# A change to a kernel

A Trainium2 kernel in Tile. Each change is traced through the code before it is run; then its result is given, and at the end why.

## The inputs

From the reference program:

~~~python
D_MODEL = 2048
BATCH = 1
SEQ = 256
DEPTH = 1
HEAD_DIM = 128
DIL_GROUPS = ((128, 1), (512, 4), (2048, 16))
HEADS_PER_DIL_GROUP = 4
N_HEADS_A = HEADS_PER_DIL_GROUP * len(DIL_GROUPS)
N_HEADS_B = 4
WIDTH_A = N_HEADS_A * HEAD_DIM
WIDTH_B = N_HEADS_B * HEAD_DIM
A_OUT = HEADS_PER_DIL_GROUP * HEAD_DIM
D_IN = 3 * WIDTH_A + 3 * WIDTH_B + 2 * D_MODEL
D_FF = 5632
CONV_WIDTH = 3
PLE_DIM = 256
BLOCK = 128
RMS_EPS = 1e-6
ALIBI_MAX = 8.0
kernel_name = 'hybrid_dilated_stickbreak_convffn'
_drawn_inputs = setup_inputs
def setup_inputs(seed: int = 0) -> dict:
    key = jax.random.key(seed)
    ks = jax.random.split(key, 20)
    f32 = jnp.float32
    def nrm(k, shape, scale):
        return jax.random.normal(k, shape, f32) * scale
    def gain(k):
        return 1.0 + 0.05 * jax.random.normal(k, (DEPTH, D_MODEL), f32)
    return {
        'x': nrm(ks[0], (BATCH, SEQ, D_MODEL), 1.0),
        'p': nrm(ks[1], (DEPTH, BATCH, SEQ, PLE_DIM), 1.0),
        'g_mix_pre': gain(ks[2]),
        'w_in': nrm(ks[3], (DEPTH, D_MODEL, D_IN), D_MODEL ** -0.5),
        'w_branch_a': nrm(ks[4], (DEPTH, A_OUT, D_MODEL), A_OUT ** -0.5),
        'w_branch_b': nrm(ks[5], (DEPTH, WIDTH_B, D_MODEL), WIDTH_B ** -0.5),
        'w_out': nrm(ks[6], (DEPTH, D_MODEL, D_MODEL), D_MODEL ** -0.5),
        'g_mix_post': gain(ks[7]),
        'g_ffn_pre': gain(ks[8]),
        'w_up': nrm(ks[9], (DEPTH, D_MODEL, 2 * D_FF), D_MODEL ** -0.5),
        'conv_w': nrm(ks[10], (DEPTH, CONV_WIDTH, 2 * D_FF), CONV_WIDTH ** -0.5),
        'conv_b': nrm(ks[11], (DEPTH, 2 * D_FF), 0.01),
        'w_down': nrm(ks[12], (DEPTH, D_FF, D_MODEL), D_FF ** -0.5),
        'g_ffn_post': gain(ks[13]),
        'w_ple_in': nrm(ks[14], (DEPTH, PLE_DIM, D_MODEL), PLE_DIM ** -0.5),
        'w_ple_gate': nrm(ks[15], (DEPTH, D_MODEL, D_MODEL), D_MODEL ** -0.5),
    }
def setup_inputs(seed=0):
    import zlib
    import numpy as np
    out = dict(_drawn_inputs(seed))
    spreads = {}
    factors = {'conv_b': 7.201}
    for name, (base, spread) in spreads.items():
        noise = np.random.default_rng([zlib.crc32(name.encode()), seed]).standard_normal(out[name].shape)
        drawn = base * np.exp(spread * noise) if base else spread * noise
        out[name] = __import__('jax').numpy.asarray(drawn.astype(out[name].dtype))
    for name, factor in factors.items():
        out[name] = (out[name] * factor).astype(out[name].dtype)
    return out
~~~

## The kernel

This version passes the check below. Parts that the changes do not touch are left out, as marked.

~~~python
import math
from contextlib import ExitStack
import concourse.bass as bass
import concourse.tile as tile
from concourse import mybir
from concourse._compat import with_exitstack
F32 = mybir.dt.float32
F32R = mybir.dt.float32r
AF = mybir.ActivationFunctionType
OP = mybir.AluOpType
PSUM = bass.MemoryType.PSUM
T = 256
D = 2048
KT = D // 128
DH = 128
NS = 4
NFF = 44
NQ = 4
QT = NFF // NQ
WA, WB = 12, 4
EPS = 1e-6
# ... lines 22 to 25 left out
FIRST = 4
HEAD = 7
EARLY = 8
# ... lines 29 to 34 stand in the diff
STEPS = [(11, 15)] + [(1, 3, 3, 11, 11, 15)] * 3
PACE = {1: (1, 1, 2, 2), 2: (2,), 3: (2,)}
def _plan():
# ... lines 38 to 43 stand in the diff
        return ("w_in", q0[kind][0] + c * NS + s if c < 3 else q0[kind][1] + s)
    for s in range(NS):
        qk = [head(kind, s, c) for kind in "qk" for c in range(4)]
        if s == 0:
            add("first", qk[:HEAD], KT, single)
        for c in range(HEAD if s == 0 else 0, 8):
            add(("qk", s, c), [qk[c]], KT)
        add(("v", s), [head("v", s, c) for c in range(4)], KT, single)
    o = 3 * (WA + WB)
    for j in range(0, KT, 4):
        gates = [[("w_in", o + kind * KT + n) for n in range(j, j + 4)] for kind in range(2)]
        if j == 0:
# ... lines 56 to 85 stand in the diff
    _, cols, runs = group
    if isinstance(runs[0], tuple):
# ... lines 88 to 94 stand in the diff
    wraw = ctx.enter_context(tc.tile_pool(name="wraw", bufs=NRAW))
    wsp = ctx.enter_context(tc.tile_pool(name="wsp", bufs=NSPL))
    tmp = ctx.enter_context(tc.tile_pool(name="tmp", bufs=1))
    ctx.enter_context(tc.manual_schedule())
    def f(ap):
        return ap.bitcast(F32)
    def scope(name, **kw):
# ... lines 102 to 123 stand in the diff
        if i in sums:
            r = stream[sums[i][0]] if sums[i][1] else None
        gone.append(gone[-1] if r is None or i in sums_of else r + 1)
    assert place[NE] == NE
# ... lines 128 to 133 stand in the diff
    first_block, lent = 0, []
# ... lines 135 to 141 stand in the diff
            k = KT // 2 + 4 * n
            hi[i], lo[i] = (acts[:, k + j:k + j + 2].rearrange("p a b -> p (a b)") for j in (0, 2))
    def reach(i):
        room = int(at["look"]) + 1
        while i < NI and (room > 0 or i in lent):
# ... lines 147 to 149 left out
    def high(i, a=0, b=1024, src=None):
# ... lines 151 to 153 left out
        if i in sums:
            for n, x in enumerate(weight_sums(i)):
                ACT.activation(hi[i][:, n * 512:(n + 1) * 512], x, AF.Copy)
            return
        if i in part:
            b = 512
        ACT.activation(hi[i][:, a:b], raw[i][:, a:b] if src is None else src, AF.Copy)
# ... lines 161 to 189 stand in the diff
        DVE.tensor_tensor(lo[i][:, a:b], raw[i][:, a:b] if src is None else src, f(hi[i][:, a:b]), OP.subtract)
    waiting, jobs, mps = [], [], {}
    def defer(*stages):
        waiting.append(list(stages))
    def due():
        if waiting:
            jobs.append(waiting.pop(0))
# ... lines 197 to 199 left out
    def lows(upto):
        while at["low"] < upto:
            low(at["low"])
            at["low"] += 1
        while at["load"] in place and at["load"] < gone[at["low"]] + NRAW:
            load(place[at["load"]])
            at["load"] += 1
    def tick(i):
        now = due()
        for act, _ in now:
            act and act()
        before = at["high"]
# ... lines 212 to 216 left out
        late = len(waiting) > 2
        for _, dve in now:
# ... lines 219 to 221 left out
        for _, dve in now:
            late or dve and dve()
    def flush():
        while waiting or jobs:
# ... lines 226 to 230 left out
    def block(n=1):
        b = at["block"]
        at["block"] = b + n
        i, c = divmod(b, 8)
        if c == 0:
            tick(i)
        return hi[i][:, c * 128:(c + n) * 128], lo[i][:, c * 128:(c + n) * 128]
    def item():
        h, l = block(8)
        return [(h[:, n:n + 512], l[:, n:n + 512]) for n in (0, 512)]
    plan = iter(_plan())
    def group(key):
        g = next(plan)
        assert g[0] == key, (g[0], key)
        k0, k1 = g[2][0][0], g[2][-1][-1]
        return [(c, k - k0, k == k0, k == k1) for c, k in _order(g)]
    def mul(ps, rhs, first, last, turned=False):
        wh, wl = block()
        if turned:
            PE.matmul(ps[:, :T], wl, rhs[:, :T], start=False, stop=False, skip_group_check=True)
        PE.matmul(ps, wh, rhs, start=first, stop=last, skip_group_check=True)
        if not turned:
            PE.matmul(ps[:, :T], wl, rhs[:, :T], start=False, stop=last, skip_group_check=True)
    held = []
    def mul_first(pss, c, rhs, first=True, late=0):
        ps, (wh, wl) = pss[c], block()
# ... lines 257 to 259 left out
        while c == len(pss) - 1 and len(held) > late:
            ps, wh, rhs = held.pop(0)
            PE.matmul(ps[:, T:], wh, rhs[:, T:], start=False, stop=False, skip_group_check=True)
    def mul1(ps, rhs, first, last):
        wh, wl = block()
        PE.matmul(ps, wh, rhs[:, :T], start=first, stop=False, skip_group_check=True)
        PE.matmul(ps, wh, rhs[:, T:], start=False, stop=False, skip_group_check=True)
        PE.matmul(ps, wl, rhs[:, :T], start=False, stop=last, skip_group_check=True)
    def mul3(ps, rhs, first=False):
        wh, wl = block()
# ... lines 270 to 272 left out
    banks = {"of": [], "n": 0}
    def bank():
        pool, bufs = banks["of"][banks["n"] % len(banks["of"])]
        banks["n"] += 1
        return pool.tile([128, 2 * T], F32, name="mm", bufs=bufs)
# ... lines 278 to 285 stand in the diff
                mul(ps, src[:, k], first, last, n == turned)
        return ps
    def both(ps, then):
        t1 = []
        def act():
            t1.append(tmp.tile([128, T], F32, name="t1", bufs=2))
            ACT.activation(t1[0], ps[:, T:], AF.Copy)
        def sum_to(out):
            DVE.tensor_tensor(out, ps[:, :T], t1[0], OP.add)
            return out
        return act, lambda: then(sum_to)
    def temp(name="s", bufs=4):
        return tmp.tile([128, T], F32, name=name, bufs=bufs)
    eps32 = keep.tile([128, 32], F32, name="epsb")
    epsb = eps32[:, :1]
    gh = keep.tile([128, 4 * KT + KT * T], F32, name="gh")
    g, h = gh[:, :4 * KT], gh[:, 4 * KT:].rearrange("p (k t) -> p k t", k=KT)
    u = keep.tile([128, KT, 2 * T], F32R, name="u", tag="u")
    yT = keep.tile([128, 2 * NS, 2 * T], F32R, name="yT", tag="acc")
    sq = keep.tile([128, 2, T], F32, name="sq")
    pTs = keep.tile([128, 2, 2 * T], F32R, name="pTs")
    ones = keep.tile([128, 128], F32R, name="ones")
    R = keep.tile([128, T], F32, name="R")
    cw = keep.tile([128, 2 * NFF, 4], F32, name="cw")
    Rc = keep.tile([128, 16], F32, name="Rc")
    def stats(t):
        return keep.tile([128, 8], F32, name=f"st{t}")
    for t in range(2):
        stats(t)
    def gain(n, k):
        return g[:, n * KT + k:n * KT + k + 1]
    def usplit(dst, k, src, gn=None, low=True):
        ACT.activation(dst[:, k, :T], src, AF.Copy, scale=1.0 if gn is None else gn)
        if low:
            ulow(dst, k, src, gn)
    def ulow(dst, k, src, gn=None):
        if gn is None:
            DVE.tensor_tensor(dst[:, k, T:], src, f(dst[:, k, :T]), OP.subtract)
        else:
            DVE.scalar_tensor_tensor(dst[:, k, T:], src, gn, f(dst[:, k, :T]), op0=OP.mult, op1=OP.subtract)
    def square(src):
        s2 = temp("t", 3)
        ACT.activation(s2, src, AF.Square)
        return s2
    def squares(src, k):
        if k < 2:
            return lambda: ACT.activation(sq[:, k], src[:, k], AF.Square), None
        s2 = []
        return (lambda: s2.append(square(src[:, k])),
                lambda: DVE.tensor_tensor(sq[:, k % 2], sq[:, k % 2], s2[0], OP.add))
    def squares2(src, ks):
        s2 = []
        def act():
            for k in ks:
                s2.append(sq if k == 0 else tmp.tile([128, 2, T], F32, name="s2", bufs=2))
                ACT.activation(s2[-1], src[:, k:k + 2], AF.Square)
        def dve():
            for k, t in zip(ks, s2):
                if k:
                    DVE.tensor_tensor(sq, sq, t, OP.add)
        return act, dve
    def rstd(ps):
        ln = tmp.tile([128, T], F32, name="ln")
        ACT.activation(ln, ps[:, :T], AF.Ln, scale=1.0 / D, bias=epsb)
        ms = tmp.tile([128, T], F32, name="ms")
        DVE.tensor_scalar(ms, ps[:, :T], 1.0 / D, EPS, op0=OP.mult, op1=OP.add)
        y = tmp.tile([128, T], F32, name="y")
        ACT.activation(y, ln, AF.Exp, scale=-0.5)
        DVE.scalar_tensor_tensor(ln, y, -0.5, y, op0=OP.mult, op1=OP.mult)
        DVE.tensor_tensor(ms, ms, ln, OP.mult)
        DVE.scalar_tensor_tensor(R, ms, 1.5, y, op0=OP.add, op1=OP.mult)
    def halves():
        sp = tmp.tile([128, 2 * T], F32R, name="sp", tag="s2", bufs=2)
# ... lines 359 to 362 left out
    def total(ps, sp):
        for n in range(2):
            PE.matmul(ps[:, :T], ones, sp[:, n * T:(n + 1) * T], start=n == 0, stop=n == 1)
        rstd(ps)
    Rq = tmp.tile([128, T], F32, name="Rq", tag="ms")
    H = T // 2
# ... lines 369 to 371 left out
    G = 4 * KT
# ... lines 373 to 399 left out
    pm1 = ctx.enter_context(tc.tile_pool(name="pm1", bufs=1, space=PSUM))
    pat_sc, pat = scope("pat", space=PSUM)
    banks["of"] = [(pm1, 4)]
    pss = [bank() for _ in range(4)]
# ... lines 404 to 407 left out
        for _ in range(n):
# ... lines 409 to 418 left out
        for n, (i, a, b, src) in enumerate(pieces(k)):
# ... lines 420 to 435 left out
    sp, w0 = None, []
    for c, k, first, last in todo:
# ... lines 438 to 469 left out
        def then(sum_to):
            st, r = (Q, Rq) if c < 4 else (K, R)
            n = "q" if c < 4 else "k"
            if c % 4 == 0:
                st[s] = (ab.tile([128, 4, T], F32, name=n), ab.tile([128, 2, 640 if c < 4 else 896], F32R, name=n + "s"))
            DVE.tensor_tensor(st[s][0][:, c % 4], sum_to(temp()), r, OP.mult)
# ... lines 476 to 488 left out
    for c, ps in enumerate(pss):
# ... lines 490 to 494 left out
    pr = bank()
# ... lines 496 to 523 left out
        (q, qs), (k, ks) = Q[s], K[s]
# ... lines 525 to 547 left out
        ps = pat.tile([128, 512], F32, name="z")
# ... lines 549 to 554 left out
        ACT.activation(l1, l1, AF.Exp, scale=-1.0)
        ACT.activation(l1, l1, AF.Ln, bias=1.0)
        DVE.scalar_tensor_tensor(l1, z, 0.0, l1, op0=OP.max, op1=OP.add)
# ... lines 558 to 578 left out
        pt = [ab.tile([128, 2, 768], F32R, name="pt0"), ab.tile([128, 384], F32, name="pt1")]
# ... lines 580 to 626 left out
        for _ in v_units(s):
            att_step()
    gates = {}
    pt = [temp("t", 3) for _ in range(2)]
    for k in range(2):
        nc.sync.dma_start(pt[k], pT[:, k])
        defer((None, None), (None, None), (lambda k=k: usplit(pTs, k, pt[k], low=False), lambda k=k: ulow(pTs, k, pt[k])))
    def by_token(key, ps, src, at=()):
        assert next(plan)[0] == key
        nk = src.shape[1]
# ... lines 637 to 649 left out
    def times(o, ps, then=None):
        def dve():
            for t in range(2):
                DVE.tensor_tensor(o[:, t], o[:, t], ps[t], OP.mult)
                then and DVE.tensor_tensor(o[:, t], o[:, t], then[:, t], OP.add)
        defer((None, dve))
    def turn_merged(j, o):
        ps = [bank() for _ in range(2)]
# ... lines 658 to 669 left out
    idt = tmp.tile([128, 128], F32, name="idt", tag="ga", bufs=3)
# ... lines 671 to 677 left out
    def combine(p):
        ks, y = (p, p + 8), []
# ... lines 680 to 683 left out
        def dve():
            x = y[0]
            DVE.scalar_tensor_tensor(x[:, S3], h[:, ks[0], H:], gain(0, ks[0]), rho, op0=OP.mult, op1=OP.mult)
            DVE.scalar_tensor_tensor(x[:, A22], h[:, ks[1], H:], gain(0, ks[1]), rho, op0=OP.mult, op1=OP.mult)
            DVE.tensor_tensor(x[:, S1], x[:, S3], x[:, A22], OP.subtract)
            DVE.tensor_tensor(x[:, S2], x[:, S1], x[:, 5], OP.subtract)
            DVE.tensor_tensor(x[:, S3], x[:, 5], x[:, S3], OP.subtract)
            DVE.tensor_tensor(x[:, S4], x[:, S2], x[:, S4], OP.add)
            p == PAIRS - 1 and add_ahead(*range(2, PAIRS))
        def split(low):
            for n in range(5):
                if not low:
                    if not halves_of:
                        tag, bufs = spare.pop(0)
                        x = tmp.tile([128, 2, 1 + (tag == "s2"), 128], F32R, name="sp", tag=tag, bufs=bufs)
# ... lines 699 to 703 left out
        comb.append([])
        defer((act, dve), (lambda: split(False), lambda: split(True)))
    def three_wide(ps, x, w, first=False, last=False):
        for n, (i, j) in enumerate(((0, 0), (0, 1), (1, 0))):
            PE.matmul(ps, x[i], w[j], start=first and n == 0, stop=last and n == 2, skip_group_check=True)
# ... lines 709 to 715 stand in the diff
            c = [[x[:, 0], x[:, 1]] for x in comb[p]]
            first, last = p == 0, p == PAIRS - 1
            w11, w22 = item()
            three_wide(P1, tokens(p, 0), w11, first, last)
            if last:
# ... lines 721 to 723 left out
            q, t3 = item()
            three_wide(P5, c[S1], q, first, last)
            three_wide(P7, c[S3], t3, first, last)
            t2, t4 = item()
            three_wide(P6, c[S2], t2, first, last)
            three_wide(P4, c[A22], t4, first, last)
            w21, _ = item()
# ... lines 731 to 733 left out
        def add_to(to, ps, t, x, op=OP.add):
# ... lines 735 to 743 left out
        ks = _plain()
        for k in ks:
            w2 = item()
# ... lines 747 to 751 left out
        def ends():
            for n, o in enumerate((ga, gb)):
                for t in range(2):
                    add_to(o[:, t], c[t, n], t, o[:, t])
# ... lines 756 to 758 left out
    for j in range(0, KT, 4):
        if j:
            ga, gb = gate_groups(j, merged)
        else:
            for kind in ("ga", "gb"):
                ps = [bank() for _ in range(2)]
                for _ in by_token((kind, j), ps, u, (2, 2) if kind == "ga" else ()):
                    att_step()
                if kind == "ga":
                    while stages:
                        att_step()
# ... lines 770 to 776 stand in the diff
                    mg = mp.tile([128, KT, 2 * T], F32R, name="mg")
                    ga = gate("ga", ps)
                    rho = tmp.tile([128, H], F32, name="rho", tag="y")
                    DVE.reciprocal(rho, R[:, :H])
                    DVE.tensor_tensor(rho, rho, R[:, H:], OP.mult)
# ... lines 782 to 786 left out
        for kind, src in (("ba", yT[:, :NS]), ("bb", yT[:, NS:])):
# ... lines 788 to 795 left out
    u2 = keep.tile([128, KT, 2 * T], F32R, name="u2", tag="u")
    lend(0, u2)
    ACT.preload_act_table_set(LNEXP)
    mix = keep.tile([128, KT, T], F32, name="mix", tag="acc")
    def several(key, n, src, turned=(), even=0, at=None, mid=None):
        pss = [bank() for _ in range(n)]
        for i, (c, k, first, last) in enumerate(group(key)):
            if i == at:
                mid()
            if i < even:
                mul3(pss[c], src[:, k], first)
            else:
                mul(pss[c], src[:, k], first, last, i in turned)
        return pss
    def out_evac(j, ps):
        defer(both(ps, lambda sum_to: sum_to(mix[:, j])), squares(mix, j), scaled(mix, j, 1))
    def scaled(src, j, gi):
        return lambda: ACT.activation(src[:, j], src[:, j], AF.Copy, scale=gain(gi, j)), None
    def square_sum(last):
        DVE.tensor_tensor(sq[:, 0], sq[:, 0], sq[:, 1], OP.add)
        s2 = square(last)
        DVE.tensor_tensor(sq[:, 0], sq[:, 0], s2, OP.add)
    for j, ps in enumerate(several("out", 3, mg, (9, 14), 8, 12, lambda: turn_merged(*merged))):
        out_evac(j, ps)
    for j in range(3, KT - 1):
        if j < 7:
            inputs(4 * j - 12, 4 * j - 8)
        out_evac(j, mm(("out", j), mg))
    ps = mm(("out", KT - 1), mg, mul1)
    lows(at["high"])
    flush()
    square_sum(ps[:, :T])
# ... lines 828 to 846 stand in the diff
                ts[n] = tmp.tile([128, 2, T], F32, name="ts", tag="s2", bufs=2)
            k = 2 * n
            by = R if b - a == 1 else R.unsqueeze(1).to_broadcast([128, 2, T])
            to = (ts[n][:, a], src[:, k + a]) if b - a == 1 else (ts[n], src[:, k:k + 2])
            DVE.tensor_tensor(*to, by, OP.mult)
        def add(n, a=0, b=2):
            k = 2 * n
            if b - a == 1:
                DVE.tensor_tensor(h[:, k + a], h[:, k + a], ts[n][:, a], OP.add)
            else:
                DVE.tensor_tensor(h[:, k:k + 2], h[:, k:k + 2], ts[n], OP.add)
            for k in range(k + a, k + b):
                usplit(dst, k, h[:, k], gn[k], low=False)
# ... lines 860 to 866 stand in the diff
            at["high"] += 1
        keep_e(0)
        ahead()
        SINGLE = 4
        for c in range(2):
            scale(0, c, c + 1)
            add(0, c, c + 1)
        scale(1)
        rest(0)
# ... lines 876 to 882 stand in the diff
                    if n < KT // 2:
                        rest(2 * n)
                        n + 1 < KT // 2 and add(n + 1)
                        rest(2 * n + 1)
                        n + 2 < KT // 2 and scale(n + 2)
                if 1 < k < 5:
                    keep_e(k - 1)
                if k in (5, 9, 15):
                    ahead()
            if k < SINGLE:
                mul_first(pss, c, dst[:, k], first, FIRST if k < SINGLE - 1 else 0)
                continue
# ... lines 895 to 908 stand in the diff
        t = n // 2 % QT
        a = conv[n - n % 2]
        act_sum, dve_sum = both(ps, lambda sum_to: DVE.tensor_tensor(c[:, 2:], sum_to(temp()), R, OP.mult))
        def act2():
# ... lines 913 to 915 left out
        def dve2():
            DVE.scalar_tensor_tensor(y, c[:, 1:T + 1], cw[:, n, 1:2], y, op0=OP.mult, op1=OP.add)
            DVE.scalar_tensor_tensor(y, c[:, 0:T], cw[:, n, 0:1], y, op0=OP.mult, op1=OP.add)
            if n % 2:
# ... lines 920 to 987 stand in the diff
    a = {}
    cols = lambda t: np.ascontiguousarray(t.T.reshape(-1, 128, t.shape[0]).transpose(1, 0, 2))
    a["pT"] = cols(p[0, 0])
# ... lines 991 to 996 stand in the diff
    nh = 12
    slopes = np.exp2(-8.0 * np.arange(1, nh + 1, dtype=np.float32) / nh).astype(np.float32)
    dist = np.arange(T)[:, None] - np.arange(T)[None, :]
    bias = np.zeros((NS, 128, 1152), np.float32)
    for s in range(NS):
        parts = []
# ... lines 1003 to 1007 left out
        bias[s] = np.concatenate(parts, 1)
# ... lines 1009 to 1020 left out
    first = w[:n].transpose(1, 0, 2).reshape(128, EARLY, HEAD * 128)
    x0 = cols(x[0])[:, :EARLY]
    a["head"] = np.ascontiguousarray(np.concatenate(
# ... lines 1024 to 1030 stand in the diff
    from concourse.bass_utils import run_bass_kernel_spmd
    arrays = _arrays(**{k: np.asarray(v) for k, v in inputs.items()})
    nc = bacc.Bacc("TRN2", target_bir_lowering=False, num_devices=1, dynamic_dma_scratch_size=1024)
    args = [nc.dram_tensor(f"in_{n}", arrays[n].shape, F32, kind="ExternalInput").ap() for n in _ORDER]
    o = nc.dram_tensor("out_0", _OUT, F32, kind="ExternalOutput").ap()
    with tile.TileContext(nc) as tc:
# ... lines 1037 to 1040 stand in the diff
~~~

## The check

Each version is built for the chip and then run in the instruction-level simulator with its race detector on. The run must end, and the outputs must be finite and agree with the reference within bounds. A version can fail by a data race, a semaphore race, a deadlock, NaN or inf, wrong values, a read of memory that it has not written, or a refusal by the build. The simulator fills memory that was never written with NaN and refuses most reads of bytes that still belong to an earlier tile. Tile gives a tile its slot at its first write; tiles of one tag take their slots in the order in which the code first writes them, while other ready work may be reordered; a deadlock over slots is found when the kernel is built.

## Change 1, to the kernel above

~~~diff
--- before.py
+++ after.py
@@ -29,6 +29,8 @@
 WARM = 8
 LATE = 2
 PAIRS = 4
+DROWS = 8
+DSUM = (0, 3)
 SETTLE = dict(even=8, turned=9)
 TURNED = {("qk", s, 1): 3 for s in (2, 3)}
 TURNED |= {("qk", 1, c): n for c, n in ((0, 1), (1, 2), (2, 2), (3, 2), (4, 3))}
@@ -38,6 +40,10 @@
     plan = []
     def add(key, cols, nk, runs=None):
         plan.append((key, cols, runs or [list(range(nk))]))
+    def paired(pairs):
+        return [(4 * half + c, k) for a, b in pairs for half, k in ((0, a), (1, b), (0, b), (1, a)) for c in range(4)]
+    def whole(ks):
+        return [(c, k) for k in ks for c in range(8)]
     single = [[k] for k in range(KT)]
     q0 = {"q": (0, 3 * WA), "k": (WA, 3 * WA + WB), "v": (2 * WA, 3 * WA + 2 * WB)}
     def head(kind, s, c):
@@ -56,30 +62,40 @@
             add(("ga", j), gates[0], KT, single)
             add(("gb", j), gates[1], KT, single)
         else:
-            order = [(4 * kind + c, k) for p in range(PAIRS) for kind, k in ((0, p), (1, p + 8), (0, p + 8), (1, p))
-                     for c in range(4)]
-            order += [(c, k) for k in _plain() for c in range(8)]
+            order = paired([(p, p + 8) for p in range(PAIRS)]) + whole(_plain())
             plan.append((("gates", j), gates[0] + gates[1], order))
         add(("ba", j), [("w_branch_a", n) for n in range(j, j + 4)], NS, single[:NS])
         add(("bb", j), [("w_branch_b", n) for n in range(j, j + 4)], NS, single[:NS])
     add("out", [("w_out", j) for j in range(3)], KT, [list(range(KT - 4))] + single[KT - 4:])
     for j in range(3, KT):
         add(("out", j), [("w_out", j)], KT)
-    add(("e", 0), [("w_ple_in", j) for j in range(8)], 2)
+    e = [[("w_ple_in", j) for j in range(c, c + 4)] for c in range(0, KT, 4)]
+    for c in range(2):
+        add(("e", c), e[c], 2, single[:2])
     up = [("w_up", half * NFF + n) for n in range(NFF) for half in range(2)]
     add("up", up[:FIRST], KT, single)
     for q in range(NQ):
         for n in range(max(FIRST, q * 2 * QT), (q + 1) * 2 * QT):
             add(("up", n), [up[n]], KT)
         rows = list(range(q * QT, (q + 1) * QT))
-        add(("down", q), [("w_down", j) for j in range(3)], 0, [rows[:-2], rows[-2:-1], rows[-1:]])
-        for j in range(3, KT):
-            add(("down", q, j), [("w_down", j)], 0, [rows])
-    add(("e", 1), [("w_ple_in", j) for j in range(8, 16)], 2)
-    add("pg", [("w_ple_gate", j) for j in range(FIRST)], KT, single)
-    for j in range(FIRST, KT):
-        add(("pg", j), [("w_ple_gate", j)], KT)
+        down = [("w_down", j) for j in range(KT)]
+        plan.append((("pairs", "down", q), down[:8],
+                     paired([(rows[r], rows[r + 1]) for r in range(0, DROWS, 2)]) + whole(rows[DROWS:])))
+        for c in (8, 12):
+            add(("down", q, c), down[c:c + 4], 0, [[r] for r in rows])
+    for c in range(2, 4):
+        add(("e", c), e[c], 2, single[:2])
+    pg = [("w_ple_gate", j) for j in range(KT)]
+    add(("pg", 0), pg[:4], KT, single)
+    plan.append((("pairs", "pg"), pg[4:12],
+                 whole(range(2 * PAIRS, KT)) + paired([(2 * p, 2 * p + 1) for p in range(PAIRS)])))
+    add(("pg", 12), pg[12:], KT, single)
     return plan
+def _pairs(group):
+    key = group[0]
+    if key[0] == "gates" or key[:2] == ("pairs", "pg"):
+        return PAIRS
+    return DROWS // 2 if key[0] == "pairs" else 0
 def _plain():
     return [k for k in range(KT) if k % 8 >= PAIRS]
 def _order(group):
@@ -88,7 +104,7 @@
         return runs
     return [(c, k) for run in runs for c in range(len(cols)) for k in run]
 @with_exitstack
-def hybrid_block_kernel(ctx: ExitStack, tc: tile.TileContext, head, gx, pT, convp, bias, masks, w, out):
+def hybrid_block_kernel(ctx: ExitStack, tc: tile.TileContext, head, gx, pT, convp, bias, masks, gains, w, out):
     nc = tc.nc
     PE, DVE, ACT = nc.tensor, nc.vector, nc.scalar
     keep = ctx.enter_context(tc.tile_pool(name="keep", bufs=1))
@@ -102,22 +118,28 @@
         st = ExitStack()
         return st, st.enter_context(tc.tile_pool(name=name, bufs=1, reuse_waits="tile", **kw))
     NE = EARLY * HEAD // 8
-    stream, used, sums_of = [], 0, {}
+    stream, used, sums_of, early_sums = [], 0, {}, []
     for g in _plan():
-        if g[0][0] == "gates":
+        if _pairs(g):
             assert used % 8 == 0
-            while len(stream) < used // 8 + 2 * len(sums_of):
+            before = KT - 2 * PAIRS if g[0][:2] == ("pairs", "pg") else 0
+            while len(stream) < used // 8 + before + 2 * len(sums_of):
                 stream.append(len(stream) - 2 * len(sums_of))
-            for _ in range(PAIRS):
+            for p in range(_pairs(g)):
                 i, r = len(stream), len(stream) - 2 * len(sums_of)
                 stream += [r, None, None, r + 1]
                 sums_of[i] = i + 3
+                if g[0][0] == "pairs" and p in DSUM:
+                    early_sums.append(i)
         used += len(_order(g))
     while len(stream) < used // 8 + 2 * len(sums_of):
         stream.append(len(stream) - 2 * len(sums_of))
     NI = len(stream)
     sums = {i + 1 + n: (i, n) for i in sums_of for n in range(2)}
     part = {b for b in sums_of.values()}
+    gate_sums = sorted(sums_of)[:3 * PAIRS]
+    by_dma = {*gate_sums, *early_sums}
+    half_raw = {sums_of[i] for i in by_dma}
     place = {r: i for i, r in enumerate(stream) if r is not None}
     gone = [0]
     for i, r in enumerate(stream):
@@ -128,6 +150,8 @@
     raw, hi, lo = {}, {}, {}
     at = {"load": 0, "high": 0, "low": 0, "block": 0, "look": 0, "grow": 0, "hold": False}
     def load(i, a=0, b=1024):
+        if i in half_raw:
+            b = 512
         if i not in raw:
             raw[i] = wraw.tile([128, 1024], F32, name="raw")
         nc.sync.dma_start(raw[i][:, a:b], w[stream[i] - NE][:, a:b])
@@ -135,7 +159,7 @@
     for g in _plan():
         if g[0][0] == "e":
             assert first_block % 8 == 0
-            lent += [place[first_block // 8], place[first_block // 8 + 1]]
+            lent.append(place[first_block // 8])
         first_block += len(_order(g))
     def lend(half, acts):
         for n, i in enumerate(lent[2 * half:2 * half + 2]):
@@ -161,29 +185,43 @@
     def weight_sums(i):
         a, n = sums[i]
         w0, w1 = raw[a], raw[sums_of[a]]
-        if n == 1:
-            x = mps["mp"].tile([128, 2, 512], F32, name="wsum")
-            raw[i] = [x[:, 0], x[:, 1]]
-            DVE.tensor_tensor(x[:, 0], raw[a + 1][0], w0[:, 512:], OP.add)
-            DVE.tensor_tensor(x[:, 1], x[:, 0], w1[:, :512], OP.add)
+        if i not in raw:
+            if n == 0 or a in by_dma:
+                x = mps["mp"].tile([128, 2, 512], F32, name="wsum")
+                raw[i] = [x[:, 0], x[:, 1]]
+            else:
+                lows(i)
+                raw[i] = raw[a + 1]
+            x = raw[i]
+            if n == 0:
+                DVE.tensor_tensor(x[0], w0[:, :512], w1[:, 512:], OP.add)
+                DVE.tensor_tensor(x[1], w0[:, 512:], w1[:, 512:], OP.add)
+            else:
+                DVE.tensor_tensor(x[0], raw[a + 1][0], w0[:, 512:], OP.add)
+                DVE.tensor_tensor(x[1], x[0], w1[:, :512], OP.add)
         return raw[i]
     def add_ahead(*ms):
-        firsts = sorted(sums_of)
         for m in ms:
-            if m < len(firsts):
-                i, k = firsts[m], (4, 12, 0, 8)[m % PAIRS]
-                to = gh[:, G + k * T:G + (k + 4) * T]
-                nc.sync.dma_start(to, w[stream[i] - NE])
-                for c in (0, 512):
-                    nc.gpsimd.dma_start(to[:, c:c + 512], w[stream[i] + 1 - NE][:, 512:], accum_op=OP.add)
-                raw[i + 1] = [to[:, :512], to[:, 512:]]
+            if m < len(gate_sums):
+                k = (4, 12, 0, 8)[m % PAIRS]
+                sum_to(gate_sums[m], gh[:, G + k * T:G + (k + 4) * T])
+    def sum_to(i, to):
+        nc.sync.dma_start(to, w[stream[i] - NE])
+        for c in (0, 512):
+            nc.gpsimd.dma_start(to[:, c:c + 512], w[stream[i] + 1 - NE][:, 512:], accum_op=OP.add)
+        raw[i + 1] = [to[:, :512], to[:, 512:]]
+    def sum_early():
+        if early_sums:
+            sum_to(early_sums.pop(0), mps["mp"].tile([128, 1024], F32, name="tsum"))
     def low(i, a=0, b=1024, src=None):
         if i in sums:
             for n, x in enumerate(raw[i]):
                 to = slice(n * 512, (n + 1) * 512)
                 DVE.tensor_tensor(lo[i][:, to], x, f(hi[i][:, to]), OP.subtract)
-            if sums[i][1]:
-                add_ahead(sorted(sums_of).index(sums[i][0]) + PAIRS)
+            if sums[i][1] and sums[i][0] in gate_sums:
+                add_ahead(gate_sums.index(sums[i][0]) + PAIRS)
+            elif sums[i][1] and sums[i][0] in by_dma:
+                sum_early()
             return
         if i in part:
             b = 512
@@ -278,8 +316,8 @@
     def mm(key, src, fn=mul, ps=None, even=0, turned=None, mid=None):
         ps = bank() if ps is None else ps
         for n, (_, k, first, last) in enumerate(group(key)):
-            if n == 3 and mid:
-                mid()
+            if mid and n in mid:
+                mid[n]()
             if fn is mul1 or n < even:
                 mul1(ps[:, :T], src[:, k], first, last and fn is mul1)
             else:
@@ -709,7 +747,7 @@
     def gate_groups(j, merged):
         assert next(plan)[0] == ("gates", j)
         P1, P5, P7, P6, P4, P2 = (bank() for _ in range(6))
-        P3 = pm.tile([128, 2 * T], F32, name="sum")
+        P3 = pm.tile([128, 2 * T], F32, name="sum", tag="mm", bufs=4)
         def tokens(k, t):
             return [u[:, k, i * T + t * H:i * T + (t + 1) * H] for i in range(2)]
         for p in range(PAIRS):
@@ -770,7 +808,7 @@
                     at_sc.close()
                     pat_sc.close()
                     pm_sc, pm = scope("pm", space=PSUM)
-                    banks["of"] = [(pm1, 4), (pm, 3)] * 3 + [(pm1, 4)]
+                    banks["of"] = [(pm1, 4), (pm, 4)] * 3 + [(pm1, 4)]
                     banks["n"] = 0
                     mg_sc, mp = scope("mp")
                     mps["mp"] = mp
@@ -828,19 +866,27 @@
     DVE.tensor_scalar(mix[:, KT - 1], ps[:, :T], gain(1, KT - 1), None, op0=OP.mult)
     mg_sc.close()
     fp_sc, fp = scope("fp")
-    def turn(half, edst, src, gnext, dst, nxt):
+    def e_cols(half, after):
+        pse, n = [], 0
+        for c in range(2):
+            assert next(plan)[0] == ("e", 2 * half + c)
+            pse += [bank() for _ in range(2)]
+            for k in range(2):
+                wh, wl = block(4)
+                for t in range(2):
+                    three_wide(pse[2 * c + t], cut(pTs, k, t), (wh, wl), k == 0, k == 1)
+                    n += 1
+                    after(n)
+        return pse
+    def cut(src, k, t):
+        return [src[:, k, i * T + t * H:i * T + (t + 1) * H] for i in range(2)]
+    def turn(edst, src, dst):
         at["hold"] = True
-        pr = pm.tile([128, 2 * T], F32, name="sum")
-        pse = []
-        for i, (n, k, first, last) in enumerate(group(("e", half))):
-            if n % 2 == 0 and first:
-                pse.append(bank())
-            mul1(pse[-1][:, n % 2 * T:(n % 2 + 1) * T], pTs[:, k], first and n % 2 == 0, last)
-            if i == 3 + half:
-                PE.matmul(pr[:, :T], f(ones), sq[:, 0], start=True, stop=True)
+        pr = pm.tile([128, 2 * T], F32, name="sum", tag="mm", bufs=4)
+        pse = e_cols(0, lambda n: n == 2 and PE.matmul(pr[:, :T], f(ones), sq[:, 0], start=True, stop=True))
         rstd(pr)
         pss = [bank() for _ in range(FIRST)]
-        gn = [None if gnext is None else gain(gnext, k) for k in range(KT)]
+        gn = [gain(2, k) for k in range(KT)]
         ts = {}
         def scale(n, a=0, b=2):
             if a == 0:
@@ -860,7 +906,8 @@
         def rest(k):
             ulow(dst, k, h[:, k], gn[k])
         def keep_e(n):
-            ACT.activation(edst[:, 2 * n:2 * n + 2].rearrange("p a b -> p (a b)"), pse[n], AF.Copy)
+            c, t = divmod(n, 2)
+            ACT.activation(edst[:, t, c * 512:(c + 1) * 512], pse[n], AF.Copy)
         def ahead():
             lows(at["high"])
             high(at["high"])
@@ -876,7 +923,7 @@
         add(1)
         rest(1)
         scale(2)
-        for c, k, first, last in group(nxt):
+        for c, k, first, last in group("up"):
             if c == 0:
                 if k % 2 == 0:
                     n = k // 2 + 1
@@ -895,14 +942,35 @@
             mul(pss[c], dst[:, k], first, last, (c, k) == (1, SINGLE))
         at["hold"], at["look"], at["grow"] = False, 2, 1
         return pss
-    e0 = fp.tile([128, 8, T], F32, name="e0")
-    pss = turn(0, e0, mix, 2, u2, "up")
-    ff = keep.tile([128, KT, T], F32, name="ff", tag="acc")
+    hx = fp.tile([128, 2, D], F32, name="hx")
+    idf = fp.tile([128, 128], F32, name="idf")
+    ACT.activation(idf, idt, AF.Copy)
+    mps["mp"] = fp
+    pss = turn(hx[:, :, :D // 2], mix, u2)
+    dram = ctx.enter_context(tc.tile_pool(name="dram", bufs=1, space=bass.MemoryType.DRAM))
+    e0 = dram.tile([128, 2, D // 2], F32, name="e0")
+    nc.sync.dma_start(e0, hx[:, :, :D // 2])
+    sum_early()
+    ff = keep.tile([128, 2, D], F32, name="ff", tag="acc")
     ft = fp.tile([128, QT, 2 * T], F32R, name="ft", tag="ft")
     cpad = [fp.tile([128, T + 2], F32, name=f"cpad{n}") for n in range(4)]
     for c in cpad:
         DVE.memset(c[:, 0:2], 0.0)
     conv = {}
+    mixed = gh[:, G:].bitcast(F32R).rearrange("p (n i s h) -> p n i s h", n=PAIRS, i=2, s=4)
+    def parts(n, k1, k2):
+        y = []
+        def sums():
+            y.append(tmp.tile([128, 4, H], F32, name="y4", tag="s2", bufs=2))
+            DVE.tensor_tensor(y[0][:, 0], k1[:, H:], k2[:, H:], OP.subtract)
+            DVE.tensor_tensor(y[0][:, 1], y[0][:, 0], k1[:, :H], OP.subtract)
+            DVE.tensor_tensor(y[0][:, 2], k1[:, :H], k1[:, H:], OP.subtract)
+            DVE.tensor_tensor(y[0][:, 3], y[0][:, 1], k2[:, :H], OP.add)
+        def high():
+            ACT.activation(mixed[:, n, 0], y[0], AF.Copy)
+        def low():
+            DVE.tensor_tensor(mixed[:, n, 1], y[0], f(mixed[:, n, 0]), OP.subtract)
+        return sums, high, low
     def up_evac(n, ps):
         c = cpad[n % 4]
         y = conv[n] = tmp.tile([128, T], F32, name=f"cv{n % 2}", tag=("ga", "gb")[n % 2], bufs=LATE + 1)
@@ -920,68 +988,266 @@
                 DVE.tensor_tensor(a, a, y, OP.mult)
         st = [(act_sum, dve_sum), (act2, dve2)]
         if n % 2:
-            st.append((lambda: usplit(ft, t, a, low=False), lambda: ulow(ft, t, a)))
+            paired = t % 2 and t < DROWS
+            sums, high, low = parts(t // 2, conv[n - 3], a) if paired else (None, None, None)
+            def lower():
+                ulow(ft, t, a)
+                paired and sums()
+            st.append((lambda: usplit(ft, t, a, low=False), lower))
+            if paired:
+                st.append((high, low))
         defer(*st)
+    def home(c0):
+        def go():
+            pt = [bank() for _ in range(2)]
+            for t in range(2):
+                for k in range(4):
+                    PE.transpose(pt[t][:, k * 128:(k + 1) * 128], h[:, c0 + k, t * H:(t + 1) * H], idf)
+            defer((lambda: [ACT.activation(hx[:, t, c0 * 128:c0 * 128 + 512], pt[t], AF.Copy) for t in range(2)], None))
+        return go
+    def strassen(key, src, pairs, plain, first_plain, p1_to):
+        assert next(plan)[0] == key
+        bk = {}
+        def add(name, x, w, last=False):
+            first = name not in bk
+            if first:
+                bk[name] = bank()
+            three_wide(bk[name], x, w, first, last)
+        def plains(last):
+            for k in plain:
+                w2 = item()
+                for t in range(2):
+                    for n in range(2):
+                        add((t, n), cut(src, k, t), w2[n], last and k == plain[-1])
+        if first_plain:
+            plains(False)
+        for p, (k1, k2) in enumerate(pairs):
+            last = p == len(pairs) - 1
+            s = [[mixed[:, p, i, n] for i in range(2)] for n in range(4)]
+            w11, w22 = item()
+            add(1, cut(src, k1, 0), w11, last)
+            if last:
+                ACT.activation(p1_to, bk[1], AF.Copy)
+            add((0, 1), s[3], w22, last and first_plain)
+            q, t3 = item()
+            add(5, s[0], q, last)
+            add(7, s[2], t3, last)
+            t2, t4 = item()
+            add(6, s[1], t2, last)
+            add((1, 0), cut(src, k2, 1), t4, last and first_plain)
+            w21, _ = item()
+            add((0, 0), cut(src, k2, 0), w21, last and first_plain)
+        yield bk
+        if not first_plain:
+            plains(True)
+        yield bk
+    def quarter(c0):
+        return {(t, n): ff[:, t, c0 + n * 512:c0 + (n + 1) * 512] for t in range(2) for n in range(2)}
+    def join(o, bk):
+        tt = DVE.tensor_tensor
+        tt(o[0, 1], bk[6], o[0, 0], OP.add)
+        tt(o[1, 0], bk[7], o[0, 1], OP.add)
+        tt(o[1, 1], bk[5], o[1, 0], OP.subtract)
+        tt(o[0, 1], bk[5], o[0, 1], OP.subtract)
+    def join_to(o, bk, x):
+        tt = DVE.tensor_tensor
+        x2 = tmp.tile([128, 512], F32, name="x2", tag="s2", bufs=2)
+        tt(o[0, 0], o[0, 0], x, OP.add)
+        tt(x, bk[6], x, OP.add)
+        tt(x2, bk[7], x, OP.add)
+        tt(o[1, 0], o[1, 0], x2, OP.add)
+        tt(x, bk[5], x, OP.subtract)
+        tt(x2, bk[5], x2, OP.subtract)
+        tt(o[0, 1], o[0, 1], x, OP.add)
+        tt(o[1, 1], o[1, 1], x2, OP.add)
+    def ends(o, bk):
+        for at in ((0, 0), (0, 1), (1, 0), (1, 1)):
+            DVE.tensor_tensor(o[at], o[at], bk[at], OP.add)
+    def four(key, ps, src, late=None):
+        assert next(plan)[0] == key
+        nk = src.shape[1]
+        got = []
+        for k in range(nk):
+            if k == nk - 6 and late:
+                late()
+            got.append(block(4))
+            if k < nk - 2:
+                for t in range(2):
+                    three_wide(ps[t], cut(src, k, t), got[k], k == 0)
+        for t in range(2):
+            for k in (nk - 2, nk - 1):
+                three_wide(ps[t], cut(src, k, t), got[k], False, k == nk - 1)
     keys = [("up", n) for n in range(2 * NFF)]
     def mid():
-        total(pm.tile([128, 2 * T], F32, name="sum"), sp)
+        total(pm.tile([128, 2 * T], F32, name="sum", tag="mm", bufs=4), sp)
         ACT.preload_act_table(AF.Gelu_apprx_tanh)
         for n, ps in enumerate(pss):
             up_evac(n, ps)
     at["grow"] = 1
     defer(*[squares2(h, (k, k + 2)) for k in range(0, KT, 4)])
     for n in range(FIRST, FIRST + 2):
-        pss.append(mm(keys[n], u2))
+        pss.append(mm(keys[n], u2, mid={3: home(8 * (n - FIRST)), 11: home(8 * (n - FIRST) + 4)}))
     flush()
     sp = halves()
+    sm = tmp.tile([128, 2, 16], F32, name="sm", tag="ln")
+    ss, base, ln, ms, y1, rs = sm[:, :, :4], sm[:, :, 4:5], sm[:, :, 5:6], sm[:, :, 6:7], sm[:, :, 7:8], sm[:, :, 8:9]
+    def square_to(t, n):
+        junk = tmp.tile([128, 512], F32, name="junk", tag="s2", bufs=2)
+        ACT.activation(junk, ff[:, t, n * 512:(n + 1) * 512], AF.Square, accum_out=ss[:, t, n:n + 1])
+    def weigh(t, n):
+        o = ff[:, t, n * 512:(n + 1) * 512]
+        DVE.tensor_tensor(o, o, g3[:, n * 512:(n + 1) * 512], OP.mult)
+    def squared(ns):
+        defer((lambda: [square_to(t, n) for n in ns for t in range(2)], lambda: [weigh(t, n) for n in ns for t in range(2)]))
     for q in range(NQ):
         for n in range(max(len(pss), q * 2 * QT), (q + 1) * 2 * QT):
-            ps = mm(keys[n], u2, **dict(SETTLE, mid=mid) if n == len(pss) else {})
+            ps = mm(keys[n], u2, **dict(SETTLE, mid={3: mid}) if n == len(pss) else {})
             up_evac(n, ps)
-        if q == NQ - 1:
+        end = q == NQ - 1
+        if end:
             u3 = keep.tile([128, KT, 2 * T], F32R, name="u3", tag="u")
             lend(1, u3)
-        down = several(("down", q), 3, ft)
-        if q == NQ - 1:
+            g3 = f(u3[:, 4:8]).rearrange("p a b -> p (a b)")
+            nc.sync.dma_start(g3, gains)
+        o = quarter(0)
+        x = o[0, 0] if q == 0 else tmp.tile([128, 512], F32, name="x1", tag="s2", bufs=2)
+        s = strassen(("pairs", "down", q), ft, [(r, r + 1) for r in range(0, DROWS, 2)], range(DROWS, QT), False, x)
+        bk = next(s)
+        defer((None, (lambda bk=bk, o=o: join(o, bk)) if q == 0 else lambda bk=bk, o=o, x=x: join_to(o, bk, x)))
+        next(s)
+        defer((None, lambda bk=bk, o=o: ends(o, bk)))
+        if end:
             ACT.preload_act_table_set(LNEXP)
-        for j in range(KT):
-            if q == NQ - 1 and j == KT - 1:
+            squared(range(2))
+        for c in (2, 3):
+            ps = [bank() for _ in range(2)]
+            def hold():
+                lows(at["high"])
+                at["hold"] = True
+            four(("down", q, 4 * c), ps, ft, hold if end and c == 3 else None)
+            if end and c == 3:
                 break
-            ps = down[j] if j < 3 else mm(("down", q, j), ft)
-            def then(sum_to, j=j, q=q):
-                if q == 0:
-                    sum_to(ff[:, j])
-                else:
-                    DVE.tensor_tensor(ff[:, j], ff[:, j], sum_to(temp()), OP.add)
-            defer(both(ps, then), *([squares(ff, j), scaled(ff, j, 3)] if q == NQ - 1 else []))
-    ps = mm(("down", NQ - 1, KT - 1), ft, mul1)
-    lows(at["high"])
+            def evac(low, ps=ps, q=q, c=c):
+                for t in range(2):
+                    to = ff[:, t, c * 512:(c + 1) * 512]
+                    if low == (q > 0):
+                        if q == 0:
+                            ACT.activation(to, ps[t], AF.Copy)
+                        else:
+                            DVE.tensor_tensor(to, to, ps[t], OP.add)
+            defer((lambda evac=evac: evac(False), lambda evac=evac: evac(True)))
+            if end:
+                squared([c])
     flush()
-    DVE.tensor_tensor(ff[:, KT - 1], ff[:, KT - 1], ps[:, :T], OP.add)
-    square_sum(ff[:, KT - 1])
-    scaled(ff, KT - 1, 3)[0]()
-    e1 = fp.tile([128, 8, T], F32, name="e1", tag="ft")
-    pss = turn(1, e1, ff, None, u3, "pg")
+    def small(t):
+        DVE.scalar_tensor_tensor(ms[:, t], ss[:, t, 3:4], 1.0 / D, base[:, t], op0=OP.mult, op1=OP.add)
+        DVE.scalar_tensor_tensor(ln[:, t], y1[:, t], -0.5, y1[:, t], op0=OP.mult, op1=OP.mult)
+        DVE.tensor_tensor(ms[:, t], ms[:, t], ln[:, t], OP.mult)
+        DVE.scalar_tensor_tensor(rs[:, t], ms[:, t], 1.5, y1[:, t], op0=OP.add, op1=OP.mult)
+    def apply(a, b, ts=range(2)):
+        for t in ts:
+            DVE.scalar_tensor_tensor(hx[:, t, a:b], ff[:, t, a:b], rs[:, t], hx[:, t, a:b], op0=OP.mult, op1=OP.add)
+    DVE.tensor_reduce(base, ss[:, :, :3], axis=mybir.AxisListType.X, op=OP.add)
+    DVE.tensor_scalar(base, base, 1.0 / D, EPS, op0=OP.mult, op1=OP.add)
+    for t in range(2):
+        to = ff[:, t, 3 * 512:]
+        DVE.tensor_tensor(to, to, ps[t], OP.add)
+        square_to(t, 3)
+        ACT.activation(ln[:, t], ss[:, t, 3:4], AF.Ln, scale=1.0 / D, bias=base[:, t])
+        ACT.activation(y1[:, t], ln[:, t], AF.Exp, scale=-0.5)
+    for t in range(2):
+        small(t)
+        apply(0, 256, [t])
+    ee = fp.tile([128, 2, D], F32, name="ee", tag="ft")
+    nc.sync.dma_start(ee[:, :, :D // 2], e0)
+    turned = {}
+    def turn_back(n):
+        turned[n] = bank()
+        for k in range(2):
+            for t in range(2):
+                a = (2 * n + k) * 128
+                PE.transpose(turned[n][:, k * T + t * H:k * T + (t + 1) * H], hx[:, t, a:a + 128], idf)
+    def high3(n):
+        x, to = turned[n].rearrange("p (a b) -> p a b", a=2), u3[:, 2 * n:2 * n + 2]
+        ACT.activation(to[:, :, :T], x, AF.Copy)
+        if n < PAIRS:
+            ACT.activation(f(mixed[:, n, 0]).rearrange("p a b -> p (a b)"), turned[n], AF.Copy)
+    def low3(n):
+        x, to = turned[n].rearrange("p (a b) -> p a b", a=2), u3[:, 2 * n:2 * n + 2]
+        DVE.tensor_tensor(to[:, :, T:], x, f(to[:, :, :T]), OP.subtract)
+    def mixture(n):
+        x = f(mixed[:, n, 0]).rearrange("p a b -> p (a b)")
+        sums, high, low = parts(n, x[:, :T], x[:, T:])
+        defer((None, sums), (high, low))
+    def ahead():
+        lows(at["high"])
+        high(at["high"])
+        at["high"] += 1
+    pse = e_cols(1, lambda n: n == 6 and turn_back(0))
+    turn_back(1)
+    def keep_e(n):
+        c, t = divmod(n, 2)
+        ACT.activation(ee[:, t, D // 2 + c * 512:D // 2 + (c + 1) * 512], pse[n], AF.Copy)
+    keep_e(0)
+    keep_e(1)
+    high3(0)
+    low3(0)
+    apply(256, 512)
+    high3(1)
+    low3(1)
+    keep_e(2)
+    weigh(0, 3)
+    weigh(1, 3)
+    apply(512, 1024)
+    ps = [bank() for _ in range(2)]
+    assert next(plan)[0] == ("pg", 0)
+    for k in range(KT):
+        n = k // 2 + 2
+        if k % 2 == 0 and 1 < k and n - 1 < KT // 2:
+            turn_back(n - 1)
+            high3(n - 1)
+            low3(n - 1)
+            k == 2 and keep_e(3)
+            k in (2, 6) and apply(128 * (k + 6), 128 * (k + 6) + 512)
+        if k % 2 and k < KT - 2:
+            ahead()
+        w2 = block(4)
+        for t in range(2):
+            three_wide(ps[t], cut(u3, k, t), w2, k == 0, k == KT - 1)
+    at["hold"], at["look"], at["grow"] = False, 2, 1
     ACT.preload_act_table(AF.Sigmoid)
-    def pg_evac(j, ps, whole=False):
-        s = temp()
-        e = (e0 if j < 8 else e1)[:, j % 8]
-        first = (None, None) if whole else both(ps, lambda sum_to: sum_to(s))
-        def dve():
-            DVE.tensor_tensor(s, s, e, OP.mult)
-            o = temp("t", 3)
-            DVE.tensor_tensor(o, s, h[:, j], OP.add)
-            nc.sync.dma_start(out[:, j], o)
-        st = [(lambda: ACT.activation(s, ps[:, :T] if whole else s, AF.Sigmoid), dve)]
-        defer(*([] if whole else [both(ps, lambda sum_to: sum_to(s))]), *st)
-    for j in range(KT):
-        ps = pss[j] if j < FIRST else mm(("pg", j), u3, mul1 if j == KT - 1 else mul,
-                                             **SETTLE if j == FIRST else {})
-        pg_evac(j, ps, j == KT - 1)
+    for n in range(PAIRS):
+        mixture(n)
+    def finish(spans):
+        for t, a, b in spans:
+            o = ff[:, t, a:b]
+            DVE.tensor_tensor(o, o, ee[:, t, a:b], OP.mult)
+            DVE.tensor_tensor(o, o, hx[:, t, a:b], OP.add)
+            nc.sync.dma_start(out[:, t, a:b], o)
+    def sigmoid(ps, c, ts=range(2)):
+        for t in ts:
+            ACT.activation(ff[:, t, c * 512:(c + 1) * 512], ps[t], AF.Sigmoid)
+    defer((lambda ps=ps: sigmoid(ps, 0), lambda: finish([(t, 0, 512) for t in range(2)])))
+    o = quarter(512)
+    s = strassen(("pairs", "pg"), u3, [(2 * p, 2 * p + 1) for p in range(PAIRS)], range(2 * PAIRS, KT), True, o[0, 0])
+    bk = next(s)
+    join(o, bk)
+    ends(o, bk)
+    next(s, None)
+    for t in range(2):
+        defer((lambda t=t: ACT.activation(ff[:, t, 512:1536], ff[:, t, 512:1536], AF.Sigmoid),
+               lambda t=t: finish([(t, 512, 1536)])))
+    ps = [bank() for _ in range(2)]
+    four(("pg", 12), ps, u3)
     flush()
+    sigmoid(ps, 3, [0])
+    finish([(0, 1536, 2048)])
+    for a in (1536, 1792):
+        ACT.activation(ff[:, 1, a:a + 256], ps[1][:, a - 1536:a - 1536 + 256], AF.Sigmoid)
+        finish([(1, a, a + 256)])
     fp_sc.close()
     pm_sc.close()
-_OUT = (128, KT, T)
+_OUT = (128, 2, D)
 def _arrays(x, p, g_mix_pre, w_in, w_branch_a, w_branch_b, w_out, g_mix_post, g_ffn_pre, w_up, conv_w, conv_b,
             w_down, g_ffn_post, w_ple_in, w_ple_gate):
     import numpy as np
@@ -991,6 +1257,7 @@
     per = lambda v: v.reshape(-1, 128).T
     a["gx"] = np.ascontiguousarray(np.concatenate(
         [per(v[0]) for v in (g_mix_pre, g_mix_post, g_ffn_pre, g_ffn_post)] + [cols(x[0]).reshape(128, -1)], 1))
+    a["gains"] = np.ascontiguousarray(np.broadcast_to(g_ffn_post[0], (128, D)))
     pair = lambda v: np.ascontiguousarray(v.reshape(2, NFF, -1).transpose(1, 0, 2).reshape(2 * NFF, -1))
     taps = [pair(conv_w[0, j]) for j in range(3)] + [pair(conv_b[0])]
     a["convp"] = np.ascontiguousarray(np.stack(taps, 0).transpose(2, 1, 0))
@@ -1024,7 +1291,7 @@
         [a["gx"][:, :4 * KT], np.concatenate([x0, first], 2).reshape(128, -1)], 1))
     a["w"] = w[n:]
     return a
-_ORDER = ["head", "gx", "pT", "convp", "bias", "masks", "w"]
+_ORDER = ["head", "gx", "pT", "convp", "bias", "masks", "gains", "w"]
 def kernel(**inputs):
     import numpy as np
     import concourse.bacc as bacc
@@ -1037,4 +1304,4 @@
         hybrid_block_kernel(tc, *args, o)
     r = run_bass_kernel_spmd(nc, [{f"in_{n}": arrays[n] for n in _ORDER}], core_ids=[0])
     got = r.results[0]["out_0"]
-    return np.ascontiguousarray(got.transpose(2, 1, 0).reshape(1, T, D))
+    return np.ascontiguousarray(got.transpose(1, 0, 2).reshape(1, T, D))
~~~

### Trace

**Step 1. Inventory.**
- Constants: `DROWS = 8`, `DSUM = (0, 3)`.
- `_plan`: `e` becomes four groups of 8 blocks. Each `down` quarter becomes a paired group plus two four-column groups. `pg` becomes 4 + 8 paired + 4 columns.
- Stream: `_pairs`, `early_sums`, `by_dma`, `half_raw`. `lent` takes one item per `e` group.
- `weight_sums`, `sum_to`, `sum_early`: tags `wsum` and `tsum`, DMA accumulation.
- `mm`: `mid` becomes a dict.
- PSUM: `pm` now shares tag `mm` with 4 slots, and `banks["of"]` has 7 entries.
- `turn`: `e_cols`, `cut`, `keep_e` by token.
- New `hx`, `idf`, DRAM `e0`, and `ff` as `[128, 2, D]`. `mixed` lies over `gh[:, G:]`.
- `parts`, `home`, `strassen`, `join`, `join_to`, `ends`, `four`.
- Tail: `g3`, `sm`, `apply`, `turn_back`, `high3`, `low3`, `ee`, `finish`. The output layout and the `gains` input are new.

**Step 2. Do block counts keep items aligned?** One down quarter has 4·16 + 3·8 = 88 blocks, then 44 + 44, giving 176 = 22·8. The paired group begins on a multiple of 8, since each `up` adds 16. Each `e` group is 8 blocks, one raw item, so `lent.append(place[first_block // 8])` gives four entries and `lend` takes two per half. `pg` is 64 blocks, then 64 plain + 64 paired, then 64. `before = KT - 2 * PAIRS` = 8 items matches `whole(range(8, 16))` at 8 blocks each. The alignment is consistent.

**Step 3. Weight sums.** For p = 0 and 3, `half_raw` loads only 512 columns of the second raw. The n = 1 sum reads `w0[:, 512:]` and `w1[:, :512]`, and `part` splits only 512. The n = 0 sum comes from DMA into `tsum`, set before use by `sum_early()` and then by each n = 1 `low`. For p = 1 and 2 the second sum overwrites the first in place. Could that destroy a value still needed by `low`? `lows(i)` stands before the overwrite and finishes the low of item a+1. That line closes the question.

**Step 4. PSUM slots.** The cycle is A B A B A B A (A = `pm1`, B = `pm`). A `strassen` in `down` opens 1, (0,1), 5, 7, 6, (1,0), (0,0), then (1,1) in the plains. The eighth has the same cycle entry as bank 1, and `ACT.activation(p1_to, bk[1], AF.Copy)` has read bank 1 by then. In `pg` the plains come first, so no bank is released before the eighth. A start on A would ask for five A slots. The start depends on the count since `banks["n"] = 0`, and part of that (788 to 795) is left out. With two banks each for `ba`, `bb` and `turn_merged`, the count is 44 + 16 + 8 + 84 + 8 + 32 + 16 + 4 + 8 + 2 = 222, and 222 mod 7 = 5, a B entry. That window holds 4 A and 4 B. No deadlock shows under that reading, though it rests on unseen lines.

In `turn`, A entries are met by three of `pse` and two of `pss`. `keep_e(0)` stands before the `up` loop and frees the first.

**Step 5. `mixed` over `h`.** G = 64 and 4·2·4·128 = 4096 floats fill `gh[:, G:]` exactly. The last readers of `h` are `squares2` and the `home` transposes in groups 4 and 5. The first `mixed` write comes from `up_evac(3)`, queued in `mid` inside group 6, after `flush()`. `conv[n - 3]` has tag `ga`, 3 slots. Its slot is next wanted by stage 2 of n + 3, whereas `sums` is stage 3 of n, which is emitted earlier. This is safe.

**Step 6. `sm` under tag `ln`.** Only one slot exists there, and `rstd` in `mid` needs it. `sm` is created before, but its first write is `square_to` in the last quarter, so the slot is free for `rstd`. All of `ss[:, :, :3]` is written by `squared(range(2))` and `squared([2])` before the reduction. No NaN source appears.

**Step 7. `hx`, `e0`, `g3`.** `turn` fills `hx[:, :, :1024]` with e values and the DMA to `e0` is emitted before `home` overwrites them. `e0` is read back into `ee`, after the last use of `ft`. `g3` lies in `u3[:, 4:8]`. Its last read is `weigh(1, 3)`, before `high3(2)` writes `u3[:, 4:6]`. The lent weights in `u3[:, 8:16]` are consumed by `e_cols(1, ...)` before `high3(4)`.

**Step 8. Does each `turn_back(n)` read `hx` after the FFN branch was added?** `turn_back` reads `hx[:, t, a:a + 128]` with a = (2n + k)·128, and `apply(a, b)` adds `ff * rs` there.
- n = 0: columns 0 to 256. `apply(0, 256, [t])` runs before `e_cols(1, ...)`. Good.
- n = 1: columns 256 to 512. The order is `turn_back(1)`, `keep_e(0)`, `keep_e(1)`, `high3(0)`, `low3(0)`, then `apply(256, 512)`, then `high3(1)`.
- n = 2, 3: columns 512 to 1024, in the loop, after `apply(512, 1024)`.
- n = 4: k = 6, columns 1024 to 1280. `apply(1024, 1536)` was at k = 2.
- n = 6: k = 10, from 1536. `apply(1536, 2048)` was at k = 6.

Only n = 1 disagrees. Has any earlier line added `ff` to columns 256 to 512? Before it `hx` there is written only by `home` (and earlier by e values); `apply(0, 256, [t])` stops at 256. `high3(1)` after the apply does not help, because it reads the bank `turned[1]`, filled by the earlier transposes. Dependencies follow emission order: the apply becomes a write after that read, ordered and race free.

**Step 9. Size of the effect.** `u3[:, 2:4]` holds the residual before the FFN output is added. `high3(1)` also copies the stale bank into `mixed[:, 1, 0]`, from which `mixture(1)` builds the Strassen terms. Every `pg` product thus lacks `ff * rs * gain`, of order one, over 256 of 2048 contraction rows. With weights scaled 2048^-0.5, the logits shift by about sqrt(1/8) = 0.35. The sigmoid moves by several hundredths on every output column, multiplied by e of order one. All values stay finite.

**Step 10. Remaining places.** `apply` has one scalar pointer and SBUF operands, legal for the Vector engine. `join` and `join_to` take one PSUM input per instruction, which respects the one-PSUM-input limit in the Trainium skill's "PSUM — Partial Sum Buffer". In the printed lines GpSimd gets only accumulating DMAs into SBUF, the SWDGE feature. `finish` sends each span once. The SBUF total cannot be formed from the printed lines: `fp` grows by `hx`, `idf`, `tsum` and `wsum` after `mg` closes.

**Step 11. Weighing.** The stale transpose of step 8 is certain on every schedule and gives finite, plainly wrong gates. Slot deadlock and space are only possible, resting on unseen lines. The forecast is wrong values.

Verdict before the run: it gives wrong values (chance of passing: 4 in 100).

### Result

The version deadlocked.

~~~text
DeadlockException: Deadlock detected!
Tile mm_6112 (needed by I-6117, InstMatmult from kernel.py::1005) is waiting for a slot of tag 'mm' (without tag= or offset=, a tile's tag is its name) of pool 'pm1' (bufs=4); all of that tag's slots are held by mm_5755, mm_5757, mm_6004, mm_6084.
Tile raw_6193 (needed by I-6194, InstDMACopy from kernel.py::157) is waiting for a slot of tag 'raw' (without tag= or offset=, a tile's tag is its name) of pool 'wraw' (bufs=5); all of that tag's slots are held by raw_6054, raw_6099, raw_6101, raw_6145, raw_6147.
If the tiles on a line above must be live at the same time, raise bufs= for their tag or give some of them another tag.
  line 1303, in kernel: with tile.TileContext(nc) as tc:
~~~

## Trying a fix

`mm_6112`, first written by I-6117 at line 1005, is the second bank of `home(8)`. PE needs it inside group ("up", 5). By order and numbers, `pm1`'s four slots are likely held by `pss[0]`, `pss[2]` (`mm_5755`, `mm_5757`) and the banks of groups 4 and 5 (`mm_6004`, `mm_6084`), which are evacuated only after `mid` in group 6. The `raw_6193` line likely follows from stalled PE. The new `home` set it off by advancing `banks["n"]`. A repair can keep seven consecutive entries (4 + 3) plus one `pm` slot for the six sums, group 6 and `total`. `home` can borrow the next group's entry and that spare slot, without advancing the count. Separately, step 8's stale `turn_back(1)` must follow `apply(256, 512)`.

~~~diff
--- before.py
+++ after.py
@@ -1000,5 +1000,6 @@
     def home(c0):
         def go():
-            pt = [bank() for _ in range(2)]
+            pt = [bank(), pm.tile([128, 2 * T], F32, name="sum", tag="mm", bufs=4)]
+            banks["n"] -= 1
             for t in range(2):
                 for k in range(4):
@@ -1185,5 +1186,4 @@
         at["high"] += 1
     pse = e_cols(1, lambda n: n == 6 and turn_back(0))
-    turn_back(1)
     def keep_e(n):
         c, t = divmod(n, 2)
@@ -1194,4 +1194,5 @@
     low3(0)
     apply(256, 512)
+    turn_back(1)
     high3(1)
     low3(1)
~~~

Six held sums plus the borrowed pair make at most four slots per pool at any start of the cycle, and each pair is evacuated at a tick before the next needs it. Later banks shift by eight entries. The eight banks of the `pg` Strassen group then likely start on a `pm` entry, giving 4 + 4. The moved transpose now reads the finished residual. The SBUF total and the stretches of the schedule behind the first deadlock remain the risk. Chance of passing: 77 in 100.

The patched version was refused by the build.

~~~text
DOES NOT COMPILE: [INTERNAL_ERROR] [NCC_INLA001] Unhandled exception with message: === BIR verification failed ===
Reason: Instruction output is consumed by FP32r matmult I-7219 but is not rounded to FP32r
Instruction: I-98
Opcode: DMACopy
Instruction Source: (DMACopy: I-98)Source Kernel "kernel:"File "kernel.py",line 427
Output index: 0
Argument AP:
Access Pattern: [[4160,128],[1,1024]]
Offset: 2112
Memory Location: {gh_70}@SB<0,1280>(128x16640)#Internal DebugInfo: <gh_70||[128, 4160]>
[cut]
~~~

### A second try, on top of the first

The first fault is gone: building now passes slot allocation, and a refusal that it hid shows. BIR verification rejects a matmult on FP32r (I-7219) because DMACopy I-98 writes its operand unrounded: 1024 elements at offset 2112 = 64 + 8·256 of `gh_70`, hence `h[:, 8:12]`. `mixed = gh[:, G:].bitcast(F32R)` set it off by lending plain float32 memory to `strassen`. Later rounded writes of 512 did not clear the older DMA. A repair needs tiles of their own for rounded operands. One under tag "gh" costs no space, since `gh` is dead by then. The same slip stands where `gains` goes into `f(u3[:, 4:8])` and where `high3` copies into `f(mixed[:, n, 0])`; both need float32 tiles. The message is cut after its `Memory Location` line.

~~~diff
--- before.py
+++ after.py
@@ -958,5 +958,8 @@
         DVE.memset(c[:, 0:2], 0.0)
     conv = {}
-    mixed = gh[:, G:].bitcast(F32R).rearrange("p (n i s h) -> p n i s h", n=PAIRS, i=2, s=4)
+    def mixed_tile():
+        x = keep.tile([128, PAIRS * 8 * H], F32R, name="mixed", tag="gh")
+        return x.rearrange("p (n i s h) -> p n i s h", n=PAIRS, i=2, s=4)
+    mixed = mixed_tile()
     def parts(n, k1, k2):
         y = []
@@ -1109,6 +1112,4 @@
             u3 = keep.tile([128, KT, 2 * T], F32R, name="u3", tag="u")
             lend(1, u3)
-            g3 = f(u3[:, 4:8]).rearrange("p a b -> p (a b)")
-            nc.sync.dma_start(g3, gains)
         o = quarter(0)
         x = o[0, 0] if q == 0 else tmp.tile([128, 512], F32, name="x1", tag="s2", bufs=2)
@@ -1119,4 +1120,6 @@
         defer((None, lambda bk=bk, o=o: ends(o, bk)))
         if end:
+            g3 = keep.tile([128, D], F32, name="g3", tag="gh")
+            nc.sync.dma_start(g3, gains)
             ACT.preload_act_table_set(LNEXP)
             squared(range(2))
@@ -1162,5 +1165,5 @@
     ee = fp.tile([128, 2, D], F32, name="ee", tag="ft")
     nc.sync.dma_start(ee[:, :, :D // 2], e0)
-    turned = {}
+    turned, xs = {}, {}
     def turn_back(n):
         turned[n] = bank()
@@ -1173,11 +1176,13 @@
         ACT.activation(to[:, :, :T], x, AF.Copy)
         if n < PAIRS:
-            ACT.activation(f(mixed[:, n, 0]).rearrange("p a b -> p (a b)"), turned[n], AF.Copy)
+            tag, bufs = (("ga", LATE + 1), ("gb", LATE + 1), ("s", 4), ("s", 4))[n]
+            xs[n] = [tmp.tile([128, T], F32, name="xs", tag=tag, bufs=bufs) for _ in range(2)]
+            for k in range(2):
+                ACT.activation(xs[n][k], turned[n][:, k * T:(k + 1) * T], AF.Copy)
     def low3(n):
         x, to = turned[n].rearrange("p (a b) -> p a b", a=2), u3[:, 2 * n:2 * n + 2]
         DVE.tensor_tensor(to[:, :, T:], x, f(to[:, :, :T]), OP.subtract)
     def mixture(n):
-        x = f(mixed[:, n, 0]).rearrange("p a b -> p (a b)")
-        sums, high, low = parts(n, x[:, :T], x[:, T:])
+        sums, high, low = parts(n, xs[n][0], xs[n][1])
         defer((None, sums), (high, low))
     def ahead():
@@ -1218,4 +1223,5 @@
     at["hold"], at["look"], at["grow"] = False, 2, 1
     ACT.preload_act_table(AF.Sigmoid)
+    mixed = mixed_tile()
     for n in range(PAIRS):
         mixture(n)
~~~

Every operand that the new products read as FP32r now sits in a tile with rounded writes only. Tag "gh" passes in turn to `mixed`, `g3` and a second `mixed`, each begun after the last printed use of the one before. The eight `xs` tiles take 2, 2 and 4 slots of idle tags. No tag grows. Left-out lines that still touch `gh`, another refusal, or a numerical or race fault behind this one could still fail it. Chance of passing: 72 in 100.

The patched version passed the check.

The patch cures the deadlock and the refusal. Moving `turn_back(1)` cures step 8's stale read by the code; no run isolated it. Nor does any show that `g3` and `xs` were needed: "both need float32 tiles" is unproven. The first forecast's 4 + 4 for `pg` guessed at left-out draws. `g3` now loads only after the last `down` pairs release `mixed`, giving up an earlier load. The patched version was not run on a chip.

## Why change 1 failed

Slots are counted per tag and pool, as the first message shows, and a bank stays taken until its last read. Before the change groups 4 and 5 drew one bank each, so seven consecutive entries fitted 4 + 3 and `total` had its own `sum` slot.

The second message gives the other rule, here for a DMA from a kernel input: what a matmult reads as FP32r has to be written rounded. A bitcast rounds nothing. Before the change the printed lines used the `h` part of `gh` as plain float32.

On a chip. The build stops while the instructions are being ordered, so no program exists and nothing reaches a chip.

The trace in hindsight. Step 4 tested `strassen` and the `pse`/`pss` overlap in `turn`, and closed with "No deadlock shows under that reading". No step counted the banks held at once during `pss.append(mm(keys[n], u2, mid={3: home(...), 11: home(...)}))`, though step 4's total includes their draws; step 5 took `home` only as a reader of `h`.

Step 4's total of 222 puts the `pss` start 158 banks earlier, at 64, or 1 mod 7. That cannot be right, since the message names `pm1`. Yet even that phase gives the first and third of `pss` and the results of groups 4 and 5 to `pm`, and the second tile of the first `home` in `("up", 5)` would find it full. If the holders are as the first try reads them, `pss` starts at 0 or 2 mod 7. Then `pg`, 158 draws later, starts on a `pm1` entry, and its eight open banks ask for five `pm1` slots. On that reading step 4's 4 A and 4 B for `pg` is false, and so is its count of three `pse` banks on A, which is two. Removing the eight draws of `home` moves the `pg` start to a `pm` entry.

Step 5 checked the size and lifetime of `mixed` over `gh[:, G:]`, but not how that memory had been written. The build refused it once the deadlock was gone. Step 8's stale transpose is a real fault by the code, which no failing run reached. The patched version puts `turn_back(1)` after `apply(256, 512)`.

To carry over. When a change adds PSUM tiles between results and their delayed evacuation, and a rotation assigns them to pools, list every tile still held and count per pool across the rotation's seam, not only the total of eight. When it reuses a tile through a bitcast for FP32r operands, check the type of every write to that tile, earlier or later, as well as lifetimes.
